# A change to a kernel

A Trainium2 kernel in raw Bass. Each change is traced through the code before it is run; then its result is given, and at the end why.

## The inputs

From the reference program:

~~~python
D_MODEL = 1024
BATCH = 1
SEQ = 512
DEPTH = 2
DEC_BATCH = 8
DEC_SEQ = 1
PAST_LEN = 1024
PAGE_SIZE = 128
HEAD_DIM = 64
H_RET = 8
H_SB = 8
RET_WIDTH = H_RET * HEAD_DIM
SB_WIDTH = H_SB * HEAD_DIM
IN0_WIDTH = 4 * RET_WIDTH + 4 * SB_WIDTH
RET_CHUNK = 128
ROPE_BASE = 10000.0
Q_BLOCK = 128
H_NSA = 16
G_NSA = 2
HPG = H_NSA // G_NSA
NSA_WIDTH = H_NSA * HEAD_DIM
KV_WIDTH = G_NSA * HEAD_DIM
IN1_SIZES = (NSA_WIDTH, KV_WIDTH, KV_WIDTH, KV_WIDTH, KV_WIDTH, KV_WIDTH, KV_WIDTH, NSA_WIDTH, 3 * H_NSA)
IN1_WIDTH = NSA_WIDTH * 2 + KV_WIDTH * 6 + 3 * H_NSA
CMP_BLOCK = 32
SEL_BLOCK = 64
TOP_N = 16
WINDOW = 512
FORCE_BONUS = 1000.0
NEG_INF = -1e30
EPS = 1e-6
kernel_name = 'hybrid_retention_stickbreak_nsa_step'
~~~

The reference program's inputs, by name, type and shape:

~~~text
x_prompt: float32 [1, 512, 1024]
x_sample: float32 [8, 1, 1024]
state_ret: float32 [8, 8, 64, 64]
cache_sb_k: float32 [80, 128, 8, 64]
cache_sb_v: float32 [80, 128, 8, 64]
cache_cmp_k: float32 [80, 128, 2, 64]
cache_cmp_v: float32 [80, 128, 2, 64]
cache_sel_k: float32 [80, 128, 2, 64]
cache_sel_v: float32 [80, 128, 2, 64]
cache_win_k: float32 [8, 512, 2, 64]
cache_win_v: float32 [8, 512, 2, 64]
page_table: int32 [8, 8]
norm0_g: float32 [1024]
w_in0: float32 [1024, 4096]
ret_gn_g: float32 [8, 64]
sb_qn_g: float32 [64]
sb_kn_g: float32 [64]
w_out0: float32 [1024, 1024]
norm1_g: float32 [1024]
w_in1: float32 [1024, 2864]
nsa_qn_g: float32 [64]
cmp_kn_g: float32 [64]
sel_kn_g: float32 [64]
win_kn_g: float32 [64]
cmp_pe: float32 [32, 64]
w_cmp_k: float32 [32, 64, 64]
w_cmp_v: float32 [32, 64, 64]
w_out1: float32 [1024, 1024]
~~~

## The kernel

This version passes the check below. Parts that the changes do not touch are left out, as marked.

~~~python
import math
from contextlib import ExitStack, contextmanager
import numpy as np
import concourse.bass as bass
from concourse import mybir
F32 = mybir.dt.float32
I32 = mybir.dt.int32
ALU = mybir.AluOpType
ACT = mybir.ActivationFunctionType
AX = mybir.AxisListType
P = 128
D = 1024
KT = D // P
SEQ = 512
NT = SEQ // P
NB = 8
PAST = 1024
PAGE = 128
NPG = PAST // PAGE
DH = 64
H = 8
HW = H * DH
NHP = H // 2
CH = 512
W0 = 8 * HW
W1 = 2864
HN = 16
G = 2
HPG = HN // G
CB = 32
NCB = PAST // CB
NPB = SEQ // CB
NSB = PAST // 64
EPS = 1e-6
NEG = -1e30
SCALE = DH ** -0.5
SQ, SK, SV, SG, RQ, RK, RV, RG = range(8)
SECTION = [(i + 4) % 8 for i in range(8)]
AUX = [("ident", P), ("tri_neg", P), ("ones_neg", P), ("strict", P), ("strict_neg", P),
# ... lines 40 to 46 left out
AT = {}
# ... lines 48 to 51 left out
NAUX = _n
# ... lines 53 to 55 left out
    def put(name, a):
        a = np.asarray(a, f)
        lo, hi = AT[name]
        c[:a.shape[0], lo:hi] = a.reshape(a.shape[0], -1)
# ... lines 60 to 100 left out
    def __init__(self, eng, sem):
        self.eng, self.sem, self.n, self.base = eng, sem, 0, 0
    def done(self, ins):
        ins.then_inc(self.sem, 1)
        self.n += 1
        self.eng.wait_ge(self.sem, self.base + self.n)
    @contextmanager
    def loop(self, count, steps):
        start = self.n
        with self.eng.Fori(0, count) as i:
            self.base, self.n = i * steps + start, 0
            yield i
            assert self.n == steps, (self.n, steps)
        self.base, self.n = 0, start + count * steps
class Marks:
    def __init__(self, sem, names):
        self.sem, self.names, self.given = sem, names, 0
    def next(self, name):
        assert self.names[self.given] == name, name
        self.given += 1
        return self.sem, 1
    def at(self, name):
        return self.sem, self.names.index(name) + 1
def build(nc, ins, outs):
    with ExitStack() as ctx:
        def sb(name, shape, dt=F32):
            return ctx.enter_context(nc.sbuf_tensor(name, shape, dt))
        def sem(name):
            return ctx.enter_context(nc.semaphore(name))
        def dram(name, shape):
            return nc.dram_tensor(name, shape, F32, kind="Internal").ap()
        ps = ctx.enter_context(nc.psum_tensor("ps", [P, 8, CH], F32))
# ... lines 133 to 136 left out
        NX, NQ, NPAGES = KT * (SEQ + NB), NB * HW, 4 * HW
        arena = sb("arena", [P, NX + NQ + NPAGES])
# ... lines 139 to 146 left out
        def cst(name, rows=P):
            lo, hi = AT[name]
            return aux[0:rows, lo:hi]
        def flat(a):
            return a.rearrange("p a b -> p (a b)")
# ... lines 152 to 159 left out
        act_step, dve_step, pool_step = sem("act_step"), sem("dve_step"), sem("pool_step")
# ... lines 161 to 181 left out
        Q1, KC, VC, KS, VS, KW, VW, GATE, BG = 0, 1024, 1152, 1280, 1408, 1536, 1664, 1792, 2816
        P_OFF, PT_OFF = 2864, 3376
        N_CMP = NB * NCB + NPB
# ... lines 185 to 192 left out
        small = work[:, 2624:2880]
        KZ = 2 * SEQ + NPB
        Kz = arena[:, 0:4 * KZ].rearrange("p (g u c) -> p g u c", g=G, u=2)
        q_tok, qTs = arena[:, 4160:4672], arena[:, 4672:5184]
        p_cmp = arena[:, 5184:5696].rearrange("p (t u n) -> p t u n", t=NT, u=2)
        p_cmpT = arena[:, 5696:6208]
# ... lines 199 to 203 left out
        p_impT = arena[:, 4864:5120].rearrange("p (j c) -> p j c", j=2)
        oT1 = arena[:, 6976:7232].rearrange("p (w c) -> p w c", w=2)
        o3 = arena[:, 7232:7616]
        o_row = arena[0:NB, 7616:8640]
        slot1 = pages[:, 1:4, :]
        wcmp = [wring[:, u].rearrange("p k c -> p (k c)").rearrange("p (l m) -> p l m", l=CB) for u in range(2)]
        d_q, d_kv, d_g, d_o = (dram("d_q", (NB, D)), dram("d_kv", (NB, G, 4, DH)), dram("d_g", (NB, 3 * HN)), dram("d_o", (NB, D)))
# ... lines 211 to 217 left out
            sem(x) for x in ("cv_turned", "cv_ready", "kz_turned", "kz_T", "kz_swapped", "kz_ready"))
        nq_staged, nq_turned, nq_T, nc_s, nc_max, nc_exp, nc_p, nc_turned, nc_T = (
            sem(x) for x in ("nq_staged", "nq_turned", "nq_T", "nc_s", "nc_max", "nc_exp", "nc_p", "nc_turned", "nc_T"))
        n_s, n_max, n_p, n_t, n_av, n_o = (sem("n_" + x) for x in ("s", "max", "p", "t", "av", "o"))
        n_pt = [sem("n_pt_sel"), sem("n_pt_win")]
        r_sent, r_back = sem("r_sent"), sem("r_back")
        marks_dve = Marks(sem("sample_dve"), ["r_dup", "r_kn", "i_zero", "r_pad", "i_max", "i_p", "i_neg", "sk_max", "sv_oT", "sv_sum", "sv_done"])
        marks_pe = Marks(sem("sample_pe"), ["r_spread", "r_turned", "i_s", "i_sum", "i_o", "sk_pturned", "sv_back"])
# ... lines 226 to 230 left out
        def sec(t, s, r=None):
            return z[0:(r or rows[t]), t, s * HW:(s + 1) * HW]
        def quarters(a, e):
            return [(c // P * 32, c, min(c + P, e)) for c in range(a, e, P)]
        def heads(a):
            return a.rearrange("p (h d) -> p h d", d=DH)
        def bc(a, shape):
            return a.broadcast_to(shape)
        def page_group(eng, name, col, dst, sem_):
            src = ins[name].rearrange("n p g d -> n p (g d)")
            for m in range(4):
                page = eng.value_load(table[0:1, bass.ds(col + m, 1)], min_val=0, max_val=src.shape[0] - 1)
                eng.dma_start(dst[:, m * P:(m + 1) * P].rearrange("p (a c) -> p a c", a=1),
                              src[bass.ds(page, 1)].rearrange("n p c -> p n c")).then_inc(sem_, 16)
# ... lines 245 to 259 left out
        def by_pair(a):
            return a.rearrange("p (b a e) -> p b a e", b=NB, a=NHP)
        with nc.Block() as block:
# ... lines 263 to 294 left out
                def store(out, src):
                    sp.dma_start(out, src).then_inc(stored, 16)
                    n_store[0] += 16
# ... lines 298 to 361 left out
            def _(pool):
# ... lines 363 to 366 left out
                def load_pages(cache, before):
                    src = ins[cache].rearrange("n p h d -> n p (h d)")
                    with pool.Fori(0, NB * NPG // 4) as r:
                        for u in range(4):
                            pool.wait_ge(page_free, r * 4 + (before + u + 1))
                            page = pool.value_load(table[0:1, bass.ds(r * 4 + u, 1)], min_val=0, max_val=src.shape[0] - 1)
                            pool.dma_start(pages[:, u:u + 1, :], src[bass.ds(page, 1)].rearrange("n p c -> p n c")
                                           ).then_inc(page_loaded[u], 16)
                load_pages("cache_sb_k", 0)
                with pool.Fori(0, NT) as t:
                    pool.wait_ge(ret_staged, t + 1)
                    nc.gpsimd.tensor_tensor(heads(kd), heads(qk_st[:, HW:2 * HW]),
                                            bc(cst("k_decay").unsqueeze(2), [P, H, DH]), ALU.mult).then_inc(ret_kd, 1)
                    pool.wait_ge(ret_kv, t + 1)
                load_pages("cache_sb_v", NB * NPG)
                pool.wait_ge(mm_done, 5 * (10 + NC1))
                nc.gpsimd.memset(wring[:], 0.0).then_inc(wz, 1)
                pool.wait_ge(wz, 1)
                for v, wname in enumerate(("w_cmp_k", "w_cmp_v")):
                    for g in range(G):
                        pool.dma_start(wcmp[v][g * DH:(g + 1) * DH, :, g * DH:(g + 1) * DH],
                                       ins[wname].rearrange("l d e -> d l e")).then_inc(wcmp_loaded[v], 16)
                for win, loaded, used in (("cache_win_k", sk_loaded, sk_turned), ("cache_win_v", sv_loaded, sv_used)):
                    with pool.Fori(0, NB) as b:
                        pool.wait_ge(used, b * 3 + 3)
                        pool.dma_start(slot1[:, 2].rearrange("p (t c) -> p t c", t=4),
                                       ins[win][bass.ds(b, 1)].rearrange("b (t p) g d -> p (b t) (g d)", p=P)).then_inc(loaded[2], 16)
            kT_s = xflat[:, 1024:1536]
            def q_s(h2):
                return xflat[:, 1536 + h2 * 512:2048 + h2 * 512]
            def sp_s(h2, s):
                off = 2560 + h2 * 1280 + [0, 512, 896, 1152][s]
                return xflat[:, off:off + (NT - s) * P]
            def a_s(h2, s):
                off = RQ * HW + h2 * HW
                return z[:, s, off:off + (NT - s) * P]
            def xk(w):
                return arena[:, 4672 + w * 512:5184 + w * 512]
            win_neg = arena[0:NB * G, 7200:7712]
            tmp3 = work[:, 2048:2560]
            o3b = small[:, 64:192]
            def nmax(u):
                return small[:, 16 + u % 8:17 + u % 8]
            def dens(u):
                t, h2, br = units[u]
                c = 32 + 6 * (t % 2) + 2 + 2 * br + h2
                return small[:, c:c + 1]
            units = [(t, h2, br) for t in range(NT) for h2 in range(2) for br in range(2)]
            blocks = [(h2, s) for h2 in range(2) for s in (3, 2, 1, 0)]
            NBK = len(blocks)
            @block.tensor
            def _(pe):
                ident = cst("ident")
                def turn(source, done_sem, ready_sem, free_sem, before):
                    for t in range(NT + 1):
                        n, r = before + t, rows[t]
                        pe.wait_ge(ready_sem, n + 1) if ready_sem is not None else None
                        if t >= 2:
                            pe.wait_ge(free_sem, n - 1)
                        for k in range(KT):
                            b = 4 + 2 * (t % 2) + k // 4
                            mm = pe.transpose(ps[:, b, (k % 4) * P:(k % 4) * P + r], source(t, k), ident[0:r, 0:r])
                        mm.then_inc(done_sem, 1)
# ... lines 430 to 490 left out
                with pe.Fori(0, NHP) as i:
# ... lines 492 to 497 left out
                    def scores(j):
                        h2, s = blocks[j]
                        pe.wait_ge(sb_sp, i * NBK + (j + 1))
                        pe.matmul(ps[:, 2 + j % 2, 0:(NT - s) * P], kT_s[:, s * P:(s + 1) * P], q_s(h2)[:, s * P:SEQ],
                                  start=True, stop=True).then_inc(sb_z, 1)
                    def values(h2):
                        pe.wait_ge(sb_a, i * NBK + (4 * h2 + 6))
                        pe.wait_ge(sb_mixed, i * 2 + (h2 + 1))
                        for t in range(NT):
                            for s in range(t + 1):
                                mm = pe.matmul(ps[:, 6, (NT * h2 + t) * DH:(NT * h2 + t + 1) * DH], a_s(h2, s)[:, (t - s) * P:(t - s + 1) * P],
                                               z[:, s, bass.ds(i * P + (SV * HW + h2 * DH), DH)], start=(s == 0), stop=(s == t))
                        mm.then_inc(sb_o, 1)
                    def sample_page(j):
                        if j % NPG == 0:
                            pe.wait_ge(ds_stage, i + 1)
                            pe.wait_ge(ds_om, i * 2 + (j // NPG + 1))
                        pe.wait_ge(page_loaded[j % 4], i * 64 + 16 * (NB * NPG // 4 + j // 4 + 1))
                        row = j % 4 * 32
                        pe.matmul(ps[row:row + 32, 7, :], a_st[:, j, :], pages[:, j % 4, :],
                                  start=(j % NPG < 4), stop=(j % NPG >= 4)).then_inc(page_free, 1)
                    scores(0)
                    scores(1)
                    for j, (h2, s) in enumerate(blocks):
                        N = (NT - s) * P
# ... lines 523 to 599 left out
                for w in range(2):
                    pe.matmul(ps[:, 5 + w, :], cst("swap"), xk(w), start=True, stop=True)
                pe.matmul(ps[:, 7, 0:NPB], cst("swap"), ckT[:, NB * NCB:N_CMP], start=True, stop=True).then_inc(kz_swapped, 1)
                pe.wait_ge(kz_ready, 1)
                pe.wait_ge(cv_ready, 1)
                with pe.Fori(0, HN // 2) as i:
                    g = i // 4
                    pe.wait_ge(nq_staged, i + 1)
                    for t in range(NT):
                        mm = pe.transpose(ps[:, 4, t * P:(t + 1) * P], q_tok[:, t * P:(t + 1) * P], ident)
                    mm.then_inc(nq_turned, 1)
                    pe.wait_ge(nq_T, i + 1)
                    for t in range(NT):
                        for h2 in range(2):
                            mm = pe.matmul(ps[:, 5, (2 * t + h2) * NPB:(2 * t + h2 + 1) * NPB], qTs[:, t * P:(t + 1) * P],
                                           Kz[:, bass.ds(g, 1), h2, 2 * SEQ:KZ], start=True, stop=True)
                    mm.then_inc(nc_s, 1)
                    def s1(u):
                        t, h2, br = units[u]
                        N = (t + 1) * P
                        pe.wait_ge(n_p, i * 16 + (u + 1))
                        pe.matmul(ps[:, u % 4, 0:N], qTs[:, t * P:(t + 1) * P], Kz[:, bass.ds(g, 1), h2, br * SEQ:br * SEQ + N],
                                  start=True, stop=True).then_inc(n_s, 1)
                    def turn_p(u):
                        t, h2, br = units[u]
                        pe.wait_ge(n_p, i * 16 + (u + 5))
                        pe.wait_ge(n_pt[br], i * 8 + (u // 2 + 1))
                        for s in range(t + 1):
                            mm = pe.transpose(ps[:, 4 + br, s * P:(s + 1) * P], z[:, u % 4, P_OFF + s * P:P_OFF + (s + 1) * P], ident)
                        mm.then_inc(n_t, 1)
                    def av(u):
                        t, h2, br = units[u]
                        pe.wait_ge(n_pt[br], i * 8 + (u // 2 + 2))
                        if u % 4 == 0:
                            pe.wait_ge(n_o, i * 4 + (t + 1))
                            pe.matmul(ps[:, 6 + t % 2, 0:P], p_cmpT[:, t * P:(t + 1) * P],
                                      cv_pair.rearrange("p (g c) -> p g c", g=G)[:, bass.ds(g, 1), :], start=True, stop=True)
                        for s in range(t + 1):
                            col = (VS, VW)[br]
                            mm = pe.matmul(ps[:, 6 + t % 2, P + br * P + h2 * DH:P + br * P + (h2 + 1) * DH],
                                           z[:, u % 4, PT_OFF + s * P:PT_OFF + (s + 1) * P],
                                           z[:, s, bass.ds(g * DH + col, DH)], start=(s == 0), stop=(s == t))
                        mm.then_inc(n_av, 1)
                    s1(0)
                    s1(1)
                    pe.wait_ge(nc_p, i + 1)
                    for t in range(NT):
                        mm = pe.transpose(ps[:, 4, t * P:(t + 1) * P], p_cmp[:, t].rearrange("p u n -> p (u n)"), ident)
                    mm.then_inc(nc_turned, 1)
                    pe.wait_ge(nc_T, i + 1)
                    for u in range(16):
                        if u + 2 < 16:
                            s1(u + 2)
                        turn_p(u)
                        if u:
                            av(u - 1)
                    av(15)
                pe.wait_ge(r_back, 48)
                pe.matmul(ps[:, 0, 0:4 * DH], cst("spread", NB * G), kn_bg, start=True, stop=True).then_inc(*marks_pe.next("r_spread"))
                pe.wait_ge(*marks_dve.at("r_dup"))
                pe.transpose(ps[:, 1, 0:P], q_dup, ident).then_inc(*marks_pe.next("r_turned"))
                pe.wait_ge(*marks_act.at("r_QT"))
                pe.matmul(ps[:, 2, 0:NB * NCB], QT, ckT[:, 0:NB * NCB], start=True, stop=True).then_inc(*marks_pe.next("i_s"))
                pe.wait_ge(*marks_dve.at("i_p"))
                for j in range(2):
                    pe.transpose(ps[:, 3, j * P:(j + 1) * P], p_imp[:, j * P:(j + 1) * P], ident)
                pe.matmul(ps[0:NB * G, 5, 0:NB * NCB], cst("group_sum"), p_imp, start=True, stop=True).then_inc(*marks_pe.next("i_sum"))
                pe.wait_ge(*marks_act.at("i_T"))
                for j in range(2):
# ... lines 669 to 681 left out
                    def turn_k(q):
                        pe.wait_ge(sk_loaded[q], (b * 64 + 64) if q < 2 else (b * 16 + 16))
                        pe.wait_ge(sk_T, b * 3 + (q + 1))
                        for m in range(4):
                            mm = pe.transpose(ps[:, 4 + q, m * P:(m + 1) * P], slot1[:, q, m * P:(m + 1) * P], ident)
                        mm.then_inc(sk_turned, 1)
# ... lines 688 to 700 left out
                with pe.Fori(0, NB) as b:
                    for q in range(3):
                        pe.wait_ge(sv_loaded[q], (b * 64 + 64) if q < 2 else (b * 16 + 16))
                        for m in range(4):
                            j = 4 * q + m
# ... lines 706 to 709 left out
                for w in range(2):
                    mm = pe.transpose(ps[:, 2, w * P:(w + 1) * P], oT1[:, w], ident)
                mm.then_inc(*marks_pe.next("sv_back"))
                pe.wait_ge(n_o, 2 + 4 * (HN // 2))
                pe.wait_ge(*marks_dve.at("sv_done"))
                turn(lambda t, k: z[0:rows[t], t, GATE + k * P:GATE + (k + 1) * P], mix_turned, None, mix_T, 5)
                pe.wait_ge(mix_T, 10)
# ... lines 717 to 720 left out
            def _(act):
                st = Steps(act, act_step)
                def rsqrt(a, n, sem_, value):
                    st.done(nc.scalar.activation(a, a, ACT.Ln, bias=EPS, scale=1.0 / n))
                    nc.scalar.activation(a, a, ACT.Exp, scale=-0.5).then_inc(sem_, 1)
                    act.wait_ge(sem_, value)
                def norm_x(layer):
                    for t in range(NT + 1):
                        r = rows[t]
                        st.done(nc.scalar.activation(work[0:r, 2 * D:3 * D], xres[0:r, t, :], ACT.Square,
                                                     accum_out=stats[0:r, 80 + t:81 + t]))
                    rsqrt(stats[:, 80:85], D, rstd_x, layer + 1)
                    for t in range(NT + 1):
                        r, n = rows[t], 5 * layer + t
                        if t >= 2:
                            act.wait_ge(xt_summed, n - 1)
                        nc.scalar.activation(work[0:r, (t % 2) * D:(t % 2 + 1) * D], xres[0:r, t, :], ACT.Copy,
                                             scale=stats[0:r, 80 + t:81 + t]).then_inc(xn_ready, 1)
                LOG_EXP = "natural_log_exp_and_others"
# ... lines 740 to 762 left out
                def softplus_tail(src, dst, sem_):
                    st.done(nc.scalar.activation(dst, src, ACT.Abs))
                    st.done(nc.scalar.activation(dst, dst, ACT.Exp, scale=-1.0))
                    nc.scalar.activation(dst, dst, ACT.Ln, bias=1.0).then_inc(sem_, 1)
# ... lines 767 to 803 left out
                    def tail_of(j):
                        h2, s = blocks[j]
                        act.wait_ge(sb_z, i * NBK + (j + 1))
                        act.wait_ge(sb_sp, i * NBK + (j + 1))
                        softplus_tail(ps[:, 2 + j % 2, 0:(NT - s) * P], (tmp, tmp2)[j % 2][:, 0:(NT - s) * P], sb_ln)
# ... lines 809 to 854 left out
                st.done(nc.scalar.activation(rk1, ps[:, 2, 0:N_CMP], ACT.Ln, bias=EPS))
                nc.scalar.activation(rk1, rk1, ACT.Exp, scale=-0.5).then_inc(cm_rstd, 1)
                with act.Fori(1, NB) as b:
                    act.wait_ge(cm_turned, b * 2 + 18)
                    page_group(act, "cache_cmp_v", b * NPG + 4, slot1[:, 1], cm_loaded[1])
                act.wait_ge(cm_proj, 2)
                nc.scalar.activation(cvT[:, 0:N_CMP], ps[:, 3, 0:N_CMP], ACT.Copy).then_inc(cvT_ready, 1)
                act.wait_ge(kz_turned, 1)
                for w in range(2):
                    nc.scalar.activation(xk(w), ps[:, w, :], ACT.Copy).then_inc(kz_T, 1)
                act.wait_ge(kz_ready, 1)
                act.sem_inc(n_p, 4)
                act.sem_inc(n_pt[1], 1)
                with st.loop(HN // 2, 0) as i:
                    nc.scalar.activation(q_tok.rearrange("p (t c) -> p t c", t=NT), z[:, 0:NT, bass.ds(i * P, P)], ACT.Copy).then_inc(nq_staged, 1)
                    act.wait_ge(nq_turned, i + 1)
                    nc.scalar.activation(qTs, ps[:, 4, :], ACT.Copy, scale=SCALE).then_inc(nq_T, 1)
                    act.wait_ge(nc_max, i + 1)
                    nc.scalar.activation(p_cmp[:, :, :, 0:NPB], p_cmp[:, :, :, 0:NPB], ACT.Exp).then_inc(nc_exp, 1)
                    act.wait_ge(nc_turned, i + 1)
                    nc.scalar.activation(p_cmpT, ps[:, 4, :], ACT.Copy).then_inc(nc_T, 1)
                    def exp(u):
                        t, h2, br = units[u]
                        N = (t + 1) * P
                        act.wait_ge(n_max, i * 16 + (u + 1))
                        act.wait_ge(n_t, i * 16 + (u + 1))
                        if u % 4 == 0:
                            act.wait_ge(n_o, i * 4 + (t + 1))
                        nc.scalar.activation(z[:, u % 4, P_OFF:P_OFF + N], ps[:, u % 4, 0:N], ACT.Exp, bias=nmax(u),
                                             accum_out=dens(u)).then_inc(n_p, 1)
                    exp(0)
                    for u in range(16):
                        t, h2, br = units[u]
                        if u + 1 < 16:
                            exp(u + 1)
                        if br == 1:
                            act.wait_ge(n_t, i * 16 + (u + 5))
                            act.wait_ge(n_av, i * 16 + (u + 1))
                            N = (t + 1) * P
                            nc.scalar.activation(z[:, u % 4, PT_OFF:PT_OFF + N], ps[:, 5, 0:N], ACT.Copy).then_inc(n_pt[1], 1)
                act.wait_ge(*marks_pe.at("r_turned"))
                nc.scalar.activation(QT, ps[:, 1, 0:P], ACT.Copy).then_inc(*marks_act.next("r_QT"))
                act.wait_ge(*marks_dve.at("i_max"))
                nc.scalar.activation(p_imp, p_imp, ACT.Exp, bias=stats[:, 4:5], accum_out=stats[:, 5:6]).then_inc(*marks_act.next("i_exp"))
                act.wait_ge(*marks_pe.at("i_sum"))
                nc.scalar.activation(arena[:, 4864:5120], ps[:, 3, 0:2 * P], ACT.Copy).then_inc(*marks_act.next("i_T"))
                act.wait_ge(*marks_dve.at("r_pad"))
                with act.Fori(0, NB) as b:
                    act.wait_ge(sk_turned, b * 3 + 2)
                    page_group(act, "cache_sel_k", b * NPG + 4, slot1[:, 1], sk_loaded[1])
                    act.wait_ge(sk_scored, b * 3 + 3)
                    nc.scalar.activation(q_st, Qpad[:, bass.ds(b * P, P)], ACT.Copy).then_inc(sk_q, 1)
                act.wait_ge(*marks_dve.at("sk_max"))
                sel, win = ps[:, 0:2, :].rearrange("p a c -> p (a c)"), ps[:, 2, :]
# ... lines 909 to 922 left out
            def _(dve):
                st = Steps(dve, dve_step)
                TT, TS, STT, RED = (nc.vector.tensor_tensor, nc.vector.tensor_scalar,
# ... lines 926 to 929 left out
                def turned_x(layer):
                    gain = cst(f"gain_in{layer}")
                    for t in range(NT + 1):
                        r, n = rows[t], 5 * layer + t
                        dve.wait_ge(xt_summed, n + 1)
                        b = 4 + 2 * (t % 2)
                        TT(xnT[:, :, t * P:t * P + r], ps[:, b:b + 2, :].rearrange("p b (k n) -> p (b k) n", k=4)[:, :, 0:r],
                           bc(gain.unsqueeze(2), [P, KT, r]), ALU.mult).then_inc(xnT_ready, 1)
# ... lines 938 to 1004 left out
                def group_norm(o, r, gate, n, sem_, wait=None):
                    mean, var = stats[0:r, 48:56], stats[0:r, 40:48]
                    st.done(RED(mean, heads(o), AX.X, ALU.add))
                    st.done(TS(mean, mean, 1.0 / DH, None, ALU.mult))
                    st.done(TT(heads(o), heads(o), bc(mean.unsqueeze(2), [r, H, DH]), ALU.subtract))
                    st.done(TT(tmp[0:r], o, o, ALU.mult))
                    RED(var, heads(tmp[0:r]), AX.X, ALU.add).then_inc(gn_sum, 1)
                    dve.wait_ge(gn_rstd, n)
                    st.done(TT(heads(o), heads(o), bc(var.unsqueeze(2), [r, H, DH]), ALU.mult))
                    st.done(TT(o, o, cst("gain_ret", r), ALU.mult))
                    TT(gate, gate, o.rearrange("p (a c) -> p a c", a=1), ALU.mult).then_inc(sem_, 1)
# ... lines 1016 to 1047 left out
                with st.loop(NHP, NBK) as i:
                    def softplus(j):
                        h2, s = blocks[j]
                        N = (NT - s) * P
                        dve.wait_ge(sb_ln, i * NBK + (j + 1))
                        st.done(STT(sp_s(h2, s), ps[:, 2 + j % 2, 0:N], 0.0, (tmp, tmp2)[j % 2][:, 0:N], ALU.max, ALU.add))
                        TT(sp_s(h2, s)[:, 0:P], sp_s(h2, s)[:, 0:P], cst("strict"), ALU.mult).then_inc(sb_sp, 1)
                    def mix(h2):
                        dve.wait_ge(sb_o, i * 2 + (h2 + 1))
                        gate = z[:, 0:NT, bass.ds(i * P + (SG * HW + h2 * DH), DH)]
                        TT(gate, gate, ps[:, 6, h2 * NT * DH:(h2 + 1) * NT * DH].rearrange("p (t d) -> p t d", d=DH), ALU.mult).then_inc(sb_mixed, 1)
                    def own_columns(b2):
                        dve.wait_ge(page_free, i * 2 * NPG + (4 + NB * NPG + NPG * (b2 + 1)))
                        TT(om[:, bass.ds(i * 2 * HW + b2 * HW, HW)], ps[:, 7, :], cst("own_head"), ALU.mult).then_inc(ds_om, 1)
# ... lines 1062 to 1077 left out
                def add_residual(n, u):
                    for t in range(NT + 1):
                        dve.wait_ge(mm_done, 5 * n + t + 1)
                        for row, a, e in (quarters(0, CH) if t == NT else [(0, 0, CH)]):
                            x = xres[0:rows[t], t, u * CH + a:u * CH + e]
                            add = TT(x, x, ps[row:row + rows[t], t, 0:e - a], ALU.add)
                        add.then_inc(bank_free, 1)
# ... lines 1085 to 1088 left out
                def squares(a, t, col, n):
                    r = rows[t]
                    x = z[0:r, t, a:a + n * DH]
                    st.done(TT(tmp3[0:r, 0:n * DH], x, x, ALU.mult))
                    return RED(stats[0:r, col:col + n], heads(tmp3[0:r, 0:n * DH]), AX.X, ALU.add)
                def scaled(a, t, col, n, gain):
                    r = rows[t]
                    x = heads(z[0:r, t, a:a + n * DH])
                    st.done(TT(x, x, bc(stats[0:r, col:col + n].unsqueeze(2), [r, n, DH]), ALU.mult))
                    return TT(x, x, bc(cst(gain, r).unsqueeze(1), [r, n, DH]), ALU.mult)
# ... lines 1099 to 1166 left out
                st.done(nc.vector.memset(small[:, 32:44], 1.0))
                nc.vector.memset(arena[:, 5184:5696], 0.0).then_inc(kz_ready, 1)
                dve.wait_ge(kz_ready, 1)
                dve.sem_inc(n_pt[0], 1)
                dve.sem_inc(n_o, 2)
                dve.sem_inc(n_t, 4)
                dve.sem_inc(n_av, 4)
                with st.loop(HN // 2, 5 + 16 + 4 * 4) as i:
                    pc = p_cmp[:, :, :, 0:NPB]
                    cs = small[:, 0:8].rearrange("p (t u) -> p t u", t=NT)
                    dve.wait_ge(nc_s, i + 1)
                    st.done(TT(pc, ps[:, 5, 0:P].rearrange("p (t u n) -> p t u n", t=NT, u=2),
                               bc(cst("cmp_neg").rearrange("p (t n) -> p t n", t=NT).unsqueeze(2), [P, NT, 2, NPB]), ALU.add))
                    st.done(RED(cs, pc, AX.X, ALU.max))
                    TT(pc, pc, bc(cs.unsqueeze(3), [P, NT, 2, NPB]), ALU.subtract).then_inc(nc_max, 1)
                    dve.wait_ge(nc_exp, i + 1)
                    st.done(RED(cs, pc, AX.X, ALU.add))
                    st.done(nc.vector.reciprocal(cs, cs))
                    st.done(TT(pc, pc, bc(cs.unsqueeze(3), [P, NT, 2, NPB]), ALU.mult))
                    TT(pc, pc, bc(cst("cmp_one").rearrange("p (t n) -> p t n", t=NT).unsqueeze(2), [P, NT, 2, NPB]), ALU.mult).then_inc(nc_p, 1)
                    def row_max(u):
                        t, h2, br = units[u]
                        N = (t + 1) * P
                        dve.wait_ge(n_s, i * 16 + (u + 1))
                        st.done(TT(ps[:, u % 4, t * P:N], ps[:, u % 4, t * P:N], cst("causal_neg"), ALU.add))
                        RED(nmax(u), ps[:, u % 4, 0:N], AX.X, ALU.max, negate=True).then_inc(n_max, 1)
                    def combine(t):
                        dve.wait_ge(n_av, i * 16 + (4 * t + 8))
                        d, c = small[:, 32 + 6 * (t % 2):38 + 6 * (t % 2)], small[:, 48:54]
                        gates = z[:, t, bass.ds(i * 6 + BG, 6)].rearrange("p (u x) -> p x u", x=3)
                        st.done(nc.vector.reciprocal(c, d))
                        st.done(TT(c.rearrange("p (x u) -> p x u", u=2), c.rearrange("p (x u) -> p x u", u=2), gates, ALU.mult))
                        TT(o3.rearrange("p (x d) -> p x d", x=6), ps[:, 6 + t % 2, 0:3 * P].rearrange("p (x d) -> p x d", x=6),
                           bc(c.unsqueeze(2), [P, 6, DH]), ALU.mult).then_inc(n_o, 1)
                        dve.wait_ge(n_o, i * 4 + (t + 3))
                        st.done(RED(o3b, o3.rearrange("p (x c) -> p c x", x=3), AX.X, ALU.add))
                        gate = z[:, t:t + 1, bass.ds(i * P + GATE, P)]
                        st.done(TT(gate, gate, o3b.rearrange("p (a c) -> p a c", a=1), ALU.mult))
                    row_max(0)
                    for u in range(16):
                        t, h2, br = units[u]
                        if u + 1 < 16:
                            row_max(u + 1)
                        if br == 0:
                            dve.wait_ge(n_t, i * 16 + (u + 5))
                            dve.wait_ge(n_av, i * 16 + (u + 1))
                            N = (t + 1) * P
                            nc.vector.tensor_copy(z[:, u % 4, PT_OFF:PT_OFF + N], ps[:, 4, 0:N]).then_inc(n_pt[0], 1)
                        if u % 4 == 1 and u > 4:
                            combine(u // 4 - 1)
                    combine(3)
                dve.wait_ge(r_back, 48)
                st.done(nc.vector.memset(Qpad, 0.0))
                dve.wait_ge(*marks_pe.at("r_spread"))
                st.done(nc.vector.tensor_copy(kn_bh, ps[:, 0, 0:4 * DH]))
                st.done(TS(q_bh, q_bh, SCALE, None, ALU.mult))
                for g in range(G):
                    ts = TS(q_dup[:, g * DH:(g + 1) * DH], q_bh, cst("own_group")[:, g:g + 1], None, ALU.mult)
                    st.done(ts) if g == 0 else ts.then_inc(*marks_dve.next("r_dup"))
                for w in range(2):
                    st.done(TT(small[:, 96:160], q_bh, kn_bh[:, 2 * w * DH:(2 * w + 1) * DH], ALU.mult))
                    red = RED(stats[:, 6 + w:7 + w], small[:, 96:160], AX.X, ALU.add)
                    st.done(red) if w == 0 else red.then_inc(*marks_dve.next("r_kn"))
                st.done(nc.vector.memset(win_neg, 0.0))
                nc.vector.memset(win_neg[:, 0:1], NEG).then_inc(*marks_dve.next("i_zero"))
# ... lines 1232 to 1290 left out
SHAPES = {
# ... lines 1292 to 1295 left out
DIRECT = ["x_prompt", "x_sample", "state_ret", "cache_sb_k", "cache_sb_v", "cache_cmp_k", "cache_cmp_v",
          "cache_sel_k", "cache_sel_v", "cache_win_k", "cache_win_v", "page_table", "w_in0", "w_out0",
          "w_in1", "w_cmp_k", "w_cmp_v", "w_out1"]
KV = (1, SEQ, G, DH)
KVS = (NB, 1, G, DH)
WB = (NB, 512, G, DH)
OUTS = [(1, SEQ, D), (NB, 1, D), (1, H, DH, DH), (NB, H, DH, DH), (1, SEQ, H, DH), (1, SEQ, H, DH),
        (NB, 1, H, DH), (NB, 1, H, DH), KV, KV, KV, KV, KV, KV, KVS, KVS, KVS, KVS, WB, WB]
def parameters(aux, inputs):
    def put(name, a):
        lo, hi = AT[name]
        aux[:, lo:hi] = a
# ... lines 1308 to 1316 left out
def kernel(**inputs):
    import concourse.bacc as bacc
    from concourse.bass_utils import run_bass_kernel_spmd
    inputs = {k: np.asarray(v) for k, v in inputs.items()}
    arrays = {name: np.ascontiguousarray(inputs[name]) for name in DIRECT}
    arrays["aux"] = parameters(constants(), inputs)
    nc = bacc.Bacc("TRN2", target_bir_lowering=False, num_devices=1)
    ins = {k: nc.dram_tensor(k, a.shape, mybir.dt.from_np(a.dtype), kind="ExternalInput").ap() for k, a in arrays.items()}
    outs = {f"o{i}": nc.dram_tensor(f"o{i}", s, F32, kind="ExternalOutput").ap() for i, s in enumerate(OUTS)}
    build(nc, ins, outs)
    r = run_bass_kernel_spmd(nc, [arrays], core_ids=[0])
    return tuple(r.results[0][f"o{i}"] for i in range(len(OUTS)))
~~~

## The check

Each version is built for the chip and then run in the instruction-level simulator with its race detector on. The run must end, and the outputs must be finite and agree with the reference within bounds. A version can fail by a data race, a semaphore race, a deadlock, NaN or inf, wrong values, a read of memory that it has not written, or a refusal by the build. The simulator fills memory that was never written with NaN and refuses most reads of bytes that still belong to an earlier tile. The race detector takes semaphore waits and drains, with what follows from them, as order. Queue order serves between TensorE's matmuls and transposes, except in the row-tile case below; on another engine it does not order a compute instruction's write after an earlier compute instruction's read, whatever the distance. It also counts as data races, when nothing orders them, two engines on one PSUM bank and 32-partition quadrant, reads included; two matmuls from different row tiles of one tiling mode into one bank and quadrant; and two Pool instructions in which different Q7 cores both read or both write the same 16 partitions, the cores being counted from each operand's start partition. A wait on an engine's compute instruction covers its earlier compute instructions. Most reads of SBUF or PSUM bytes last written under another tensor's name are refused, padding included.

## Change 1, to the kernel above

~~~diff
--- before.py
+++ after.py
@@ -204,6 +204,8 @@
         p_impT = arena[:, 4864:5120].rearrange("p (j c) -> p j c", j=2)
         oT1 = arena[:, 6976:7232].rearrange("p (w c) -> p w c", w=2)
         o3 = arena[:, 7232:7616]
+        o3s = arena[:, 7232:8000].rearrange("p (b c) -> p b c", b=2)
+        o3b = small[:, 64:192]
         o_row = arena[0:NB, 7616:8640]
         slot1 = pages[:, 1:4, :]
         wcmp = [wring[:, u].rearrange("p k c -> p (k c)").rearrange("p (l m) -> p l m", l=CB) for u in range(2)]
@@ -218,8 +220,7 @@
             sem(x) for x in ("cv_turned", "cv_ready", "kz_turned", "kz_T", "kz_swapped", "kz_ready"))
         nq_staged, nq_turned, nq_T, nc_s, nc_max, nc_exp, nc_p, nc_turned, nc_T = (
             sem(x) for x in ("nq_staged", "nq_turned", "nq_T", "nc_s", "nc_max", "nc_exp", "nc_p", "nc_turned", "nc_T"))
-        n_s, n_max, n_p, n_t, n_av, n_o = (sem("n_" + x) for x in ("s", "max", "p", "t", "av", "o"))
-        n_pt = [sem("n_pt_sel"), sem("n_pt_win")]
+        n_s, n_max, n_p, n_t, n_pt, n_av, n_o, n_mix = (sem("n_" + x) for x in ("s", "max", "p", "t", "pt", "av", "o", "mix"))
         r_sent, r_back = sem("r_sent"), sem("r_back")
         marks_dve = Marks(sem("sample_dve"), ["r_dup", "r_kn", "i_zero", "r_pad", "i_max", "i_p", "i_neg", "sk_max", "sv_oT", "sv_sum", "sv_done"])
         marks_pe = Marks(sem("sample_pe"), ["r_spread", "r_turned", "i_s", "i_sum", "i_o", "sk_pturned", "sv_back"])
@@ -386,6 +387,16 @@
                     for g in range(G):
                         pool.dma_start(wcmp[v][g * DH:(g + 1) * DH, :, g * DH:(g + 1) * DH],
                                        ins[wname].rearrange("l d e -> d l e")).then_inc(wcmp_loaded[v], 16)
+                st = Steps(pool, pool_step)
+                pool.sem_inc(n_mix, 2)
+                with st.loop(HN // 2, 2 * NT) as i:
+                    for t in range(NT):
+                        pool.wait_ge(n_o, i * 4 + (t + 3))
+                        st.done(nc.gpsimd.tensor_tensor(o3b, o3s[:, t % 2, 0:P], o3s[:, t % 2, P:2 * P], ALU.add))
+                        st.done(nc.gpsimd.tensor_tensor(o3b, o3b, o3s[:, t % 2, 2 * P:3 * P], ALU.add))
+                        gate = z[:, t:t + 1, bass.ds(i * P + GATE, P)]
+                        nc.gpsimd.tensor_tensor(gate, gate, o3b.rearrange("p (a c) -> p a c", a=1), ALU.mult).then_inc(n_mix, 1)
+                        pool.wait_ge(n_mix, i * 4 + (t + 3))
                 for win, loaded, used in (("cache_win_k", sk_loaded, sk_turned), ("cache_win_v", sv_loaded, sv_used)):
                     with pool.Fori(0, NB) as b:
                         pool.wait_ge(used, b * 3 + 3)
@@ -404,7 +415,6 @@
                 return arena[:, 4672 + w * 512:5184 + w * 512]
             win_neg = arena[0:NB * G, 7200:7712]
             tmp3 = work[:, 2048:2560]
-            o3b = small[:, 64:192]
             def nmax(u):
                 return small[:, 16 + u % 8:17 + u % 8]
             def dens(u):
@@ -602,36 +612,39 @@
                 pe.matmul(ps[:, 7, 0:NPB], cst("swap"), ckT[:, NB * NCB:N_CMP], start=True, stop=True).then_inc(kz_swapped, 1)
                 pe.wait_ge(kz_ready, 1)
                 pe.wait_ge(cv_ready, 1)
+                def turn_q():
+                    for t in range(NT):
+                        mm = pe.transpose(ps[:, 0, t * P:(t + 1) * P], q_tok[:, t * P:(t + 1) * P], ident)
+                    mm.then_inc(nq_turned, 1)
+                pe.wait_ge(nq_staged, 1)
+                turn_q()
                 with pe.Fori(0, HN // 2) as i:
                     g = i // 4
-                    pe.wait_ge(nq_staged, i + 1)
-                    for t in range(NT):
-                        mm = pe.transpose(ps[:, 4, t * P:(t + 1) * P], q_tok[:, t * P:(t + 1) * P], ident)
-                    mm.then_inc(nq_turned, 1)
-                    pe.wait_ge(nq_T, i + 1)
-                    for t in range(NT):
-                        for h2 in range(2):
-                            mm = pe.matmul(ps[:, 5, (2 * t + h2) * NPB:(2 * t + h2 + 1) * NPB], qTs[:, t * P:(t + 1) * P],
-                                           Kz[:, bass.ds(g, 1), h2, 2 * SEQ:KZ], start=True, stop=True)
-                    mm.then_inc(nc_s, 1)
                     def s1(u):
                         t, h2, br = units[u]
                         N = (t + 1) * P
                         pe.wait_ge(n_p, i * 16 + (u + 1))
                         pe.matmul(ps[:, u % 4, 0:N], qTs[:, t * P:(t + 1) * P], Kz[:, bass.ds(g, 1), h2, br * SEQ:br * SEQ + N],
-                                  start=True, stop=True).then_inc(n_s, 1)
+                                  start=True, stop=False)
+                        pe.matmul(ps[:, u % 4, t * P:N], ident, cst("causal_neg"), start=False, stop=True).then_inc(n_s, 1)
                     def turn_p(u):
                         t, h2, br = units[u]
                         pe.wait_ge(n_p, i * 16 + (u + 5))
-                        pe.wait_ge(n_pt[br], i * 8 + (u // 2 + 1))
+                        pe.wait_ge(n_pt, i * 16 + (u + 1))
                         for s in range(t + 1):
                             mm = pe.transpose(ps[:, 4 + br, s * P:(s + 1) * P], z[:, u % 4, P_OFF + s * P:P_OFF + (s + 1) * P], ident)
                         mm.then_inc(n_t, 1)
+                    def turn_c(t):
+                        pe.wait_ge(nc_p, i + 1)
+                        pe.wait_ge(nc_T, i * 4 + (t + 1))
+                        pe.transpose(ps[:, 6 + t % 2, 3 * P:4 * P], p_cmp[:, t].rearrange("p u n -> p (u n)"), ident).then_inc(nc_turned, 1)
                     def av(u):
                         t, h2, br = units[u]
-                        pe.wait_ge(n_pt[br], i * 8 + (u // 2 + 2))
+                        pe.wait_ge(n_pt, i * 16 + (u + 3))
                         if u % 4 == 0:
                             pe.wait_ge(n_o, i * 4 + (t + 1))
+                        if u % 4 == 3:
+                            pe.wait_ge(nc_T, i * 4 + (t + 3))
                             pe.matmul(ps[:, 6 + t % 2, 0:P], p_cmpT[:, t * P:(t + 1) * P],
                                       cv_pair.rearrange("p (g c) -> p g c", g=G)[:, bass.ds(g, 1), :], start=True, stop=True)
                         for s in range(t + 1):
@@ -640,19 +653,28 @@
                                            z[:, u % 4, PT_OFF + s * P:PT_OFF + (s + 1) * P],
                                            z[:, s, bass.ds(g * DH + col, DH)], start=(s == 0), stop=(s == t))
                         mm.then_inc(n_av, 1)
+                    pe.wait_ge(nq_T, i + 1)
                     s1(0)
+                    pe.wait_ge(nc_T, i * 4 + 2)
+                    for t in range(NT):
+                        for h2 in range(2):
+                            c = 3 * P + (2 * t + h2) * NPB
+                            mm = pe.matmul(ps[:, 6, c:c + NPB], qTs[:, t * P:(t + 1) * P],
+                                           Kz[:, bass.ds(g, 1), h2, 2 * SEQ:KZ], start=True, stop=True)
+                    mm.then_inc(nc_s, 1)
                     s1(1)
-                    pe.wait_ge(nc_p, i + 1)
-                    for t in range(NT):
-                        mm = pe.transpose(ps[:, 4, t * P:(t + 1) * P], p_cmp[:, t].rearrange("p u n -> p (u n)"), ident)
-                    mm.then_inc(nc_turned, 1)
-                    pe.wait_ge(nc_T, i + 1)
+                    s1(2)
                     for u in range(16):
-                        if u + 2 < 16:
-                            s1(u + 2)
+                        if u + 3 < 16:
+                            s1(u + 3)
                         turn_p(u)
+                        if u % 4 == 2:
+                            turn_c(u // 4)
                         if u:
                             av(u - 1)
+                        if u == 14:
+                            pe.wait_ge(nq_staged, i + 2)
+                            turn_q()
                     av(15)
                 pe.wait_ge(r_back, 48)
                 pe.matmul(ps[:, 0, 0:4 * DH], cst("spread", NB * G), kn_bg, start=True, stop=True).then_inc(*marks_pe.next("r_spread"))
@@ -710,7 +732,7 @@
                 for w in range(2):
                     mm = pe.transpose(ps[:, 2, w * P:(w + 1) * P], oT1[:, w], ident)
                 mm.then_inc(*marks_pe.next("sv_back"))
-                pe.wait_ge(n_o, 2 + 4 * (HN // 2))
+                pe.wait_ge(n_mix, 2 + 4 * (HN // 2))
                 pe.wait_ge(*marks_dve.at("sv_done"))
                 turn(lambda t, k: z[0:rows[t], t, GATE + k * P:GATE + (k + 1) * P], mix_turned, None, mix_T, 5)
                 pe.wait_ge(mix_T, 10)
@@ -864,15 +886,12 @@
                     nc.scalar.activation(xk(w), ps[:, w, :], ACT.Copy).then_inc(kz_T, 1)
                 act.wait_ge(kz_ready, 1)
                 act.sem_inc(n_p, 4)
-                act.sem_inc(n_pt[1], 1)
-                with st.loop(HN // 2, 0) as i:
-                    nc.scalar.activation(q_tok.rearrange("p (t c) -> p t c", t=NT), z[:, 0:NT, bass.ds(i * P, P)], ACT.Copy).then_inc(nq_staged, 1)
-                    act.wait_ge(nq_turned, i + 1)
-                    nc.scalar.activation(qTs, ps[:, 4, :], ACT.Copy, scale=SCALE).then_inc(nq_T, 1)
-                    act.wait_ge(nc_max, i + 1)
-                    nc.scalar.activation(p_cmp[:, :, :, 0:NPB], p_cmp[:, :, :, 0:NPB], ACT.Exp).then_inc(nc_exp, 1)
-                    act.wait_ge(nc_turned, i + 1)
-                    nc.scalar.activation(p_cmpT, ps[:, 4, :], ACT.Copy).then_inc(nc_T, 1)
+                act.sem_inc(n_pt, 2)
+                act.sem_inc(nc_T, 2)
+                nc.scalar.activation(q_tok.rearrange("p (t c) -> p t c", t=NT), z[:, 0:NT, 0:P], ACT.Copy).then_inc(nq_staged, 1)
+                act.wait_ge(nq_turned, 1)
+                nc.scalar.activation(qTs, ps[:, 0, :], ACT.Copy, scale=SCALE).then_inc(nq_T, 1)
+                with act.Fori(0, HN // 2) as i:
                     def exp(u):
                         t, h2, br = units[u]
                         N = (t + 1) * P
@@ -883,15 +902,27 @@
                         nc.scalar.activation(z[:, u % 4, P_OFF:P_OFF + N], ps[:, u % 4, 0:N], ACT.Exp, bias=nmax(u),
                                              accum_out=dens(u)).then_inc(n_p, 1)
                     exp(0)
+                    exp(1)
                     for u in range(16):
                         t, h2, br = units[u]
-                        if u + 1 < 16:
-                            exp(u + 1)
-                        if br == 1:
-                            act.wait_ge(n_t, i * 16 + (u + 5))
-                            act.wait_ge(n_av, i * 16 + (u + 1))
-                            N = (t + 1) * P
-                            nc.scalar.activation(z[:, u % 4, PT_OFF:PT_OFF + N], ps[:, 5, 0:N], ACT.Copy).then_inc(n_pt[1], 1)
+                        N = (t + 1) * P
+                        if u + 2 < 16:
+                            exp(u + 2)
+                        if u == 0:
+                            act.wait_ge(nc_max, i + 1)
+                            nc.scalar.activation(p_cmp[:, :, :, 0:NPB], p_cmp[:, :, :, 0:NPB], ACT.Exp).then_inc(nc_exp, 1)
+                        act.wait_ge(n_t, i * 16 + (u + 5))
+                        act.wait_ge(n_av, i * 16 + (u + 1))
+                        nc.scalar.activation(z[:, u % 4, PT_OFF:PT_OFF + N], ps[:, 4 + br, 0:N], ACT.Copy).then_inc(n_pt, 1)
+                        if u % 4 == 2:
+                            act.wait_ge(nc_turned, i * 4 + (t + 1))
+                            nc.scalar.activation(p_cmpT[:, t * P:(t + 1) * P], ps[:, 6 + t % 2, 3 * P:4 * P], ACT.Copy).then_inc(nc_T, 1)
+                        if u == 8:
+                            nc.scalar.activation(q_tok.rearrange("p (t c) -> p t c", t=NT), z[:, 0:NT, bass.ds(i * P + P, P)],
+                                                 ACT.Copy).then_inc(nq_staged, 1)
+                        if u == 14:
+                            act.wait_ge(nq_turned, i + 2)
+                            nc.scalar.activation(qTs, ps[:, 0, :], ACT.Copy, scale=SCALE).then_inc(nq_T, 1)
                 act.wait_ge(*marks_pe.at("r_turned"))
                 nc.scalar.activation(QT, ps[:, 1, 0:P], ACT.Copy).then_inc(*marks_act.next("r_QT"))
                 act.wait_ge(*marks_dve.at("i_max"))
@@ -1167,54 +1198,51 @@
                 st.done(nc.vector.memset(small[:, 32:44], 1.0))
                 nc.vector.memset(arena[:, 5184:5696], 0.0).then_inc(kz_ready, 1)
                 dve.wait_ge(kz_ready, 1)
-                dve.sem_inc(n_pt[0], 1)
                 dve.sem_inc(n_o, 2)
                 dve.sem_inc(n_t, 4)
                 dve.sem_inc(n_av, 4)
-                with st.loop(HN // 2, 5 + 16 + 4 * 4) as i:
+                with st.loop(HN // 2, 5 + 4 * 2) as i:
                     pc = p_cmp[:, :, :, 0:NPB]
                     cs = small[:, 0:8].rearrange("p (t u) -> p t u", t=NT)
-                    dve.wait_ge(nc_s, i + 1)
-                    st.done(TT(pc, ps[:, 5, 0:P].rearrange("p (t u n) -> p t u n", t=NT, u=2),
-                               bc(cst("cmp_neg").rearrange("p (t n) -> p t n", t=NT).unsqueeze(2), [P, NT, 2, NPB]), ALU.add))
-                    st.done(RED(cs, pc, AX.X, ALU.max))
-                    TT(pc, pc, bc(cs.unsqueeze(3), [P, NT, 2, NPB]), ALU.subtract).then_inc(nc_max, 1)
-                    dve.wait_ge(nc_exp, i + 1)
-                    st.done(RED(cs, pc, AX.X, ALU.add))
-                    st.done(nc.vector.reciprocal(cs, cs))
-                    st.done(TT(pc, pc, bc(cs.unsqueeze(3), [P, NT, 2, NPB]), ALU.mult))
-                    TT(pc, pc, bc(cst("cmp_one").rearrange("p (t n) -> p t n", t=NT).unsqueeze(2), [P, NT, 2, NPB]), ALU.mult).then_inc(nc_p, 1)
+                    def cmp_max():
+                        dve.wait_ge(nc_s, i + 1)
+                        st.done(TT(pc, ps[:, 6, 3 * P:4 * P].rearrange("p (t u n) -> p t u n", t=NT, u=2),
+                                   bc(cst("cmp_neg").rearrange("p (t n) -> p t n", t=NT).unsqueeze(2), [P, NT, 2, NPB]), ALU.add))
+                        st.done(RED(cs, pc, AX.X, ALU.max))
+                        TT(pc, pc, bc(cs.unsqueeze(3), [P, NT, 2, NPB]), ALU.subtract).then_inc(nc_max, 1)
+                    def cmp_weights():
+                        dve.wait_ge(nc_exp, i + 1)
+                        st.done(RED(cs, pc, AX.X, ALU.add))
+                        st.done(nc.vector.reciprocal(cs, cs))
+                        st.done(TT(pc, pc, bc(cs.unsqueeze(3), [P, NT, 2, NPB]), ALU.mult))
+                        TT(pc, pc, bc(cst("cmp_one").rearrange("p (t n) -> p t n", t=NT).unsqueeze(2), [P, NT, 2, NPB]), ALU.mult).then_inc(nc_p, 1)
                     def row_max(u):
                         t, h2, br = units[u]
-                        N = (t + 1) * P
                         dve.wait_ge(n_s, i * 16 + (u + 1))
-                        st.done(TT(ps[:, u % 4, t * P:N], ps[:, u % 4, t * P:N], cst("causal_neg"), ALU.add))
-                        RED(nmax(u), ps[:, u % 4, 0:N], AX.X, ALU.max, negate=True).then_inc(n_max, 1)
+                        RED(nmax(u), ps[:, u % 4, 0:(t + 1) * P], AX.X, ALU.max, negate=True).then_inc(n_max, 1)
                     def combine(t):
                         dve.wait_ge(n_av, i * 16 + (4 * t + 8))
+                        dve.wait_ge(n_mix, i * 4 + (t + 1))
                         d, c = small[:, 32 + 6 * (t % 2):38 + 6 * (t % 2)], small[:, 48:54]
                         gates = z[:, t, bass.ds(i * 6 + BG, 6)].rearrange("p (u x) -> p x u", x=3)
                         st.done(nc.vector.reciprocal(c, d))
                         st.done(TT(c.rearrange("p (x u) -> p x u", u=2), c.rearrange("p (x u) -> p x u", u=2), gates, ALU.mult))
-                        TT(o3.rearrange("p (x d) -> p x d", x=6), ps[:, 6 + t % 2, 0:3 * P].rearrange("p (x d) -> p x d", x=6),
+                        TT(o3s[:, t % 2].rearrange("p (x d) -> p x d", x=6), ps[:, 6 + t % 2, 0:3 * P].rearrange("p (x d) -> p x d", x=6),
                            bc(c.unsqueeze(2), [P, 6, DH]), ALU.mult).then_inc(n_o, 1)
                         dve.wait_ge(n_o, i * 4 + (t + 3))
-                        st.done(RED(o3b, o3.rearrange("p (x c) -> p c x", x=3), AX.X, ALU.add))
-                        gate = z[:, t:t + 1, bass.ds(i * P + GATE, P)]
-                        st.done(TT(gate, gate, o3b.rearrange("p (a c) -> p a c", a=1), ALU.mult))
                     row_max(0)
+                    row_max(1)
+                    row_max(2)
+                    cmp_max()
                     for u in range(16):
-                        t, h2, br = units[u]
-                        if u + 1 < 16:
-                            row_max(u + 1)
-                        if br == 0:
-                            dve.wait_ge(n_t, i * 16 + (u + 5))
-                            dve.wait_ge(n_av, i * 16 + (u + 1))
-                            N = (t + 1) * P
-                            nc.vector.tensor_copy(z[:, u % 4, PT_OFF:PT_OFF + N], ps[:, 4, 0:N]).then_inc(n_pt[0], 1)
+                        if u + 3 < 16:
+                            row_max(u + 3)
+                        if u == 1:
+                            cmp_weights()
                         if u % 4 == 1 and u > 4:
                             combine(u // 4 - 1)
                     combine(3)
+                dve.wait_ge(n_mix, 2 + 4 * (HN // 2))
                 dve.wait_ge(r_back, 48)
                 st.done(nc.vector.memset(Qpad, 0.0))
                 dve.wait_ge(*marks_pe.at("r_spread"))
~~~

### Trace

1. Hunks in order.
- Adds `o3s` (arena 7232:8000, two halves) and moves `o3b` up.
- Merges `n_pt` into one semaphore and adds `n_mix`.
- GpSimd gains a loop that sums `o3s` into `o3b` and gates `z`.
- Removes the old `o3b` line.
- PE: `turn_q` goes to bank 0, compressed scores to bank 6 columns 384:512. The causal mask becomes a matmul, `turn_c` writes bank 6+t%2, and the compressed value matmul moves to u%4==3.
- The final PE wait becomes `n_mix`.
- ACT: seeds `n_pt` +2 and `nc_T` +2, does all PT copies, copies `p_cmpT` per t, and prefetches q.
- DVE: drops the mask add, PT copies and mixing, and splits out `cmp_max` and `cmp_weights`.

2. Step counts. DVE has 2+3 `st.done` calls plus 2 in each of 4 combines, so 13 = `5 + 4 * 2`. Pool has 2 per t, so 8 = `2 * NT`. Other uses of `pool_step` would lie in lines left out.

3. Seeds: n_p 4, n_pt 2, nc_T 2, n_o 2, n_t 4, n_av 4, n_mix 2. Hence n_p ≥ u+5 means exp(u) is done, n_pt ≥ u+3 means copy(u), n_t ≥ u+5 means turn_p(u), and nc_T ≥ t+3 means the `p_cmpT` copy of t.

4. Can trip 0 deadlock? PE order: s1(0), cmp scores, s1(1), s1(2), s1(3), turn_p(0), s1(4), turn_p(1), av(0), s1(5), turn_p(2), turn_c(0), av(1), s1(6), turn_p(3), av(2), s1(7), turn_p(4), av(3).
- ACT order: exp0, exp1, exp2, cmp Exp, copy0, exp3, copy1, exp4, copy2, copyC0, and so on.
- s1(u+3) needs exp(u-1), which is earlier than what turn_p(u) needs.
- DVE runs row_max 0–2, cmp_max, row_max(3), row_max(4), cmp_weights. row_max(4) needs s1(4), which needs only exp0.
- exp(4) waits n_o ≥ 2, the seed. exp(8) waits n_o ≥ 3, that is combine(0). ACT issues exp(8) at u=6, and DVE issues combine(0) at u=5 after row_max(8).
- s1(8) comes at PE u=5 and needs exp(4). av(3) comes at PE u=4 and needs copy3 and copyC0, both earlier on ACT.
No cycle forms within the trip.

5. Trip boundary. `turn_q` at u=14 needs nq_staged ≥ i+2, given by ACT at u=8. ACT at u=14 waits nq_turned after copy14. `turn_q` follows av(13), which needs only copy13. av(15) needs copy15 and nc_T ≥ 6 (copyC3 at ACT u=14). All of these are reachable. On trip 7 the prefetch reads `z` columns 1024:1152, which are the KC columns and in bounds.

6. Banks 0–3.
- s1(u) overwrites bank u%4 after exp(u-4), and that exp waited on `n_max`.
- `turn_q` into bank 0 follows turn_p(14), which waited for exp(14), covering exp(12).
- The next s1(0) waits nq_T ≥ i+1, so the `qTs` read of bank 0 is over.
- The overwrite of `qTs` follows nq_turned, which covers s1(15) as an earlier PE instruction.
- The mask matmul has `start=False` on columns the first matmul has just written. The Trainium skill, "PSUM — Partial Sum Buffer", states that such a matmul accumulates where the written bit is set, so the mask is added.
- The initial `turn_q` follows kz_ready. The ACT read of bank 0 into `xk` is ordered through kz_T and DVE lines that are left out.

7. Banks 4 and 5. turn_p(u) waits n_pt ≥ u+1, which is copy(u-2), the previous reader of the same bank. copy(u) waits turn_p(u) and n_av ≥ u+1, which is av(u-4), the reader of that PT slot. exp(u) waits n_t ≥ u+1, which is turn_p(u-4). These close.

8. Bank 6 at the start of trip 0: DVE `cmp_max` reads `ps[:, 6, 3 * P:4 * P]` on all 128 partitions. PE next writes bank 6 in av(0), columns 128:192. Is that write ordered after the read? av(0) waits n_pt ≥ 3, that is copy0. ACT issues copy0 after `act.wait_ge(nc_max, i + 1)`, and nc_max follows the read. The chain holds.

9. Bank 6 at `turn_c(0)`. The transpose waits nc_p ≥ 1 and writes columns 384:512. ACT then runs `activation(p_cmpT[:, 0:P], ps[:, 6, 3 * P:4 * P], Copy).then_inc(nc_T, 1)` after `nc_turned ≥ 1`. The instruction after `turn_c(0)` on PE is av(1), with units[1] = (0, 0, 1). It writes `ps[:, 6, 256:320]` on all partitions. Is av(1) ordered against that ACT read?
- av(1) waits only `n_pt ≥ 4`, that is copy1. Since u%4 == 1, neither the `n_o` wait nor the `nc_T` wait applies. copy1 precedes copyC0 on ACT, so av(1) is not after copyC0.
- In the other direction, copyC0 waits `nc_turned`, raised by `turn_c(0)`, which precedes av(1). Before it, ACT waited n_t ≥ 7 (turn_p(2), also before av(1)) and n_av ≥ 3 (met by the seed). So copyC0 is not after av(1).
- av(2) writes columns 192:256 and waits n_pt ≥ 5 (copy2). copy2 also precedes copyC0, so av(2) is unordered too.
- Only av(3) waits `nc_T, i * 4 + (t + 3)`.
The same skill page states that two engines on one bank and quadrant collide even at disjoint columns, and the check counts this as a data race. A TensorE write and a ScalarE read of bank 6 have no order between them. This repeats for every t, on banks 6 and 7 alternately.

10. Does the `start=True` transpose of `turn_c` break an accumulation group? It falls between av(4t) and av(4t+1), where no group is open. Only bits are cleared, so av(4t)'s data stays. The compressed matmul at u%4==3 precedes av's own `start=(s == 0)`. The values are unharmed.

11. `turn_c(t)` against combine(t-2) on the same bank. av(4t) is issued earlier and waited n_o ≥ t+1, which is combine(t-2). That closes it. The compressed scores of trip i+1 write bank 6 after nc_T ≥ 4(i+1)+2, which is copyC3. Combine(2) of trip i also reads bank 6, and n_o ≥ 4i+5 is needed for it. PE waited only n_o ≥ 4i+4 at av(12). ACT's exp(12) also waited only 4i+4, and exp(0) of the next trip waits 4i+5 but comes after s1(0), with no PE wait on it before the scores. DVE issues combine(2) at u=13, after row_max(15), so `n_max` does not cover it. This is a second unordered pair on bank 6, met from trip 1.

12. Pool. All operands are in SBUF and start at partition 0, so each core keeps its own 16 partitions. Each instruction is followed by a wait. combine(t) waits n_mix ≥ t+1, which is the mix of t-2 on the same `o3s` half. `o3s` overlaps `o_row` and `win_neg`, and DVE's `win_neg` memset follows `n_mix ≥ 34`. The writer of `o_row` is in lines left out.

13. Weighing. No deadlock, build refusal or value fault shows in the printed lines. The missing order in step 9 is structural and first appears at trip 0, t=0, between av(1) writing bank 6 and ACT's `p_cmpT` copy reading it. Step 11 follows in trip 1. The forecast is a data race on a PSUM bank.

Verdict before the run: it fails with a data race (chance of passing: 4 in 100).

### Result

The version failed with a data race.

~~~text
PsumBankConflict: PSUM bank conflict (core 0): Activation READ(ps) and the earlier PE WRITE(ps) both use PSUM bank 6, partitions 0-31, and nothing orders them: the earlier instruction is PE instruction #1855 and engine Activation is only synchronized with PE instructions through #1850.
Prior Instruction I-2337 :  PE Matmult wait:S[n_pt]>=R[PE_tmp_2283] out=[dt.float32@ps_set+3264:[[4096, 128], [1, 64]]] in=[dt.float32@z_set:R[PE_tmp_2306][[20480, 128], [1, 64]], dt.float32@z_set+11568:[[20480, 128], [1, 128]]] start_tensor_calc=True stop_tensor_calc=True tile_size=(128, 128) tile_position=(0, 0)  update:S[n_av]++1
Current Instruction I-3805 : ACT Activation wait:S[nc_turned]>=R[Activation_tmp_3760] out=[dt.float32@arena_set+5696:[[10304, 128], [1, 128]]] in=[dt.float32@ps_set+3456:[[4096, 128], [1, 128]], 0, 1, 0] func=ActivationFunctionType.Copy  update:S[nc_T]++1
~~~

## Trying a fix

Step 9 found this fault: PE instruction #1855 writes offset 3264, columns 192:256 of bank 6, so it is av(2); the Activation read at 3456 is copyC0. The `nc_T` wait must precede av(4t+1). Step 11's pair needs an `n_o` wait before the compressed scores.

~~~diff
--- before.py
+++ after.py
@@ -644,6 +644,7 @@
                         if u % 4 == 0:
                             pe.wait_ge(n_o, i * 4 + (t + 1))
+                        if u % 4 == 1:
+                            pe.wait_ge(nc_T, i * 4 + (t + 3))
                         if u % 4 == 3:
-                            pe.wait_ge(nc_T, i * 4 + (t + 3))
                             pe.matmul(ps[:, 6 + t % 2, 0:P], p_cmpT[:, t * P:(t + 1) * P],
                                       cv_pair.rearrange("p (g c) -> p g c", g=G)[:, bass.ds(g, 1), :], start=True, stop=True)
@@ -657,4 +658,5 @@
                     s1(0)
                     pe.wait_ge(nc_T, i * 4 + 2)
+                    pe.wait_ge(n_o, i * 4 + 1)
                     for t in range(NT):
                         for h2 in range(2):
~~~

Every write after `turn_c(t)` now follows its copy, and the next trip's scores follow combine(2). The new risk is deadlock: copyC(t) needs exp(4t+4), which needs combine(t-1) and so av(4t-1), all issued before av(4t+1); combine(2) needs only av(11). The remaining risk lies in left-out lines, such as other `pool_step` uses or another owner of the columns that `o3s` adds. That is the smaller weight. Chance of passing: 77 in 100.

The patched version passed the check.

The pass confirms that the two waits together close both pairs on bank 6 and bring no deadlock in the simulator; the patched version was not run on a chip, and the `n_o` wait was not tested alone. The patch cures the fault. It gives up the overlap of the `p_cmpT` copy with s1(4t+6), turn_p(4t+3), s1(4t+7) and turn_p(4t+4), where these exist, and at t = 3 with `turn_q`, besides the overlap with av(4t+1) and av(4t+2) that was the fault. The forecast's "combine(2) needs only av(11)" is false: it also follows row_max(15) and `n_mix` ≥ 4i+3. Its "copyC(t) needs exp(4t+4)" holds only for t below 3, as a trip has no exp(16).

## Why change 1 failed

The Trainium skill, "PSUM — Partial Sum Buffer", gives the rule: two engines on one bank and quadrant collide even at disjoint columns. A chip is harmed when the two overlap, with status 1004 and mostly wrong reads. The original kernel transposed into bank 4, which `av` does not write, and ran `pe.wait_ge(nc_T, i + 1)` before any `turn_p`.

The trace in hindsight. Step 9 decided the run. Step 13 put av(1) first; the message names av(2), which step 9 also listed as unordered.

The counts of step 11 hold (combine(2) gives `n_o` = 4i+5, PE awaited 4i+4). The first run stopped before trip 1, and the patched version already had the wait, so that pair was never reported by a run.

Steps 2, 6 and 12 leaned on left-out lines for `pool_step`, the `xk` read and `o_row`. Step 6 had a printed closer: `pe.wait_ge(nq_staged, 1)` covers the earlier ScalarE read of bank 0. The pass of the patched version shows no fault in the simulator at any of the three.

To carry over. When a change packs a new result into spare columns of a PSUM bank that matmuls are still filling, list every TensorE write to the same bank and quadrant, the one that makes the new result included, and check that each is ordered before or after every ScalarE or VectorE access there. That covers reads of older results too, such as combine(2) in step 11. Disjoint columns give no protection between two engines within one bank and quadrant.
